# A change to a kernel

A Trainium2 kernel in raw Bass. Each change is traced through the code before it is run; then its result is given, and at the end why.

## The inputs

From the reference program:

~~~python
D_MODEL = 1024
BATCH = 1
SEQ = 128
DEPTH = 2
DEC_BATCH = 1
DEC_SEQ = 512
PAST_LEN = 128
GRID_W = 64
HEAD_DIM = 64
N_RET_HEADS = 8
N_NA_HEADS = 8
RET_WIDTH = N_RET_HEADS * HEAD_DIM
NA_WIDTH = N_NA_HEADS * HEAD_DIM
MIX_WIDTH = RET_WIDTH + NA_WIDTH
IN_WIDTH = 4 * RET_WIDTH + 3 * NA_WIDTH
D_FF = 2816
CONV_W = 3
CHUNK = 128
NA_KH_MAX = 8
NA_KW = 16
NA_QB = 16
NA_KB = 2 * NA_KW
ATTN_QBLOCK = 128
ROPE_BASE = 10000.0
EPS = 1e-6
NEG_INF = -1e9
kernel_name = "hymba_retention_natten_prefix_dit"
_drawn_inputs = setup_inputs
def setup_inputs(seed: int = 0) -> dict:
    key = jax.random.key(seed)
    ks = jax.random.split(key, 24)
    f32 = jnp.float32
    def nrm(k, shape, scale):
        return scale * jax.random.normal(k, shape, f32)
    decay_base = jnp.log(jnp.power(2.0, 5.0 + jnp.arange(N_RET_HEADS, dtype=f32)) - 1.0)
    return {
        'x_prompt': nrm(ks[0], (BATCH, SEQ, D_MODEL), 1.0),
        'x_sample': nrm(ks[1], (DEC_BATCH, DEC_SEQ, D_MODEL), 1.0),
        'c': nrm(ks[2], (DEC_BATCH, D_MODEL), 1.0),
        'cache_na_k': nrm(ks[3], (DEC_BATCH, DEPTH, PAST_LEN, N_NA_HEADS, HEAD_DIM), 1.0),
        'cache_na_v': nrm(ks[4], (DEC_BATCH, DEPTH, PAST_LEN, N_NA_HEADS, HEAD_DIM), 1.0),
        'state_ret_fwd': nrm(ks[5], (DEC_BATCH, DEPTH, N_RET_HEADS, HEAD_DIM, HEAD_DIM), 0.5),
        'state_ret_bwd': nrm(ks[6], (DEC_BATCH, DEPTH, N_RET_HEADS, HEAD_DIM, HEAD_DIM), 0.5),
        'c_ctx': nrm(ks[7], (D_MODEL,), 1.0),
        'ada_w': nrm(ks[8], (DEPTH, D_MODEL, 6 * D_MODEL), 0.5 * D_MODEL ** -0.5),
        'ada_b': nrm(ks[9], (DEPTH, 6 * D_MODEL), 0.02),
        'g_pre_mix': 1.0 + nrm(ks[10], (DEPTH, D_MODEL), 0.05),
        'g_post_mix': 1.0 + nrm(ks[11], (DEPTH, D_MODEL), 0.05),
        'g_pre_ffn': 1.0 + nrm(ks[12], (DEPTH, D_MODEL), 0.05),
        'g_post_ffn': 1.0 + nrm(ks[13], (DEPTH, D_MODEL), 0.05),
        'w_in': nrm(ks[14], (DEPTH, D_MODEL, IN_WIDTH), D_MODEL ** -0.5),
        'ret_decay_fwd': decay_base + nrm(ks[15], (DEPTH, N_RET_HEADS), 0.1),
        'ret_decay_bwd': decay_base + nrm(ks[16], (DEPTH, N_RET_HEADS), 0.1),
        'na_rpb': nrm(ks[17], (DEPTH, N_NA_HEADS, 2 * NA_KH_MAX - 1, 2 * NA_KW - 1), 0.5),
        'w_out': nrm(ks[18], (DEPTH, MIX_WIDTH, D_MODEL), MIX_WIDTH ** -0.5),
        'w_up': nrm(ks[19], (DEPTH, D_MODEL, 2 * D_FF), D_MODEL ** -0.5),
        'conv_w': nrm(ks[20], (DEPTH, CONV_W, 2 * D_FF), CONV_W ** -0.5),
        'conv_b': nrm(ks[21], (DEPTH, 2 * D_FF), 0.02),
        'w_down': nrm(ks[22], (DEPTH, D_FF, D_MODEL), D_FF ** -0.5),
    }
def setup_inputs(seed=0):
    import zlib
    import numpy as np
    out = dict(_drawn_inputs(seed))
    spreads = {}
    factors = {'state_ret_fwd': 8.0, 'state_ret_bwd': 8.0, 'conv_b': 5.187}
    for name, (base, spread) in spreads.items():
        noise = np.random.default_rng([zlib.crc32(name.encode()), seed]).standard_normal(out[name].shape)
        drawn = base * np.exp(spread * noise) if base else spread * noise
        out[name] = jnp.asarray(drawn.astype(out[name].dtype))
    for name, factor in factors.items():
        out[name] = (out[name] * factor).astype(out[name].dtype)
    return out
~~~

## The kernel

This version passes the check below. Parts that the changes do not touch are left out, as marked.

~~~python
from contextlib import ExitStack
import numpy as np
import concourse.bass as bass
from concourse import mybir
F32 = mybir.dt.float32
F32R = mybir.dt.float32r
ACT = mybir.ActivationFunctionType
ALU = mybir.AluOpType
AX = mybir.AxisListType
P = 128
D = 1024
DEPTH = 2
CTX = 128
LAT = 512
TOK = CTX + LAT
NT = TOK // P
TH = 2 * P
# ... lines 18 to 22 left out
HP = H // 2
F = 2816
KD = D // P
KF = F // P
W = 512
NB_IN = 7
W_IN_COL = [0, 1, 2, 3, 6, 5, 4]
B_TOK = 5
# ... lines 31 to 41 left out
ADA_FIRST = 2 * KD
# ... lines 43 to 82 left out
GROUPS = HP + 1
PAIRS = [(g, i) for g in range(GROUPS) for i in range(NQB)]
NPU = len(PAIRS)
# ... lines 86 to 107 left out
def build(nc, t):
    with ExitStack() as ctx:
# ... lines 110 to 117 left out
        ident = sb("ident", [P, P])
# ... lines 119 to 148 left out
        aT_hi = sb("aT_hi", [P, KD, TOK], F32R)
# ... lines 150 to 152 left out
        aT_lo = sb("aT_lo", [P, KD, TOK], F32R)
        with ExitStack() as s:
# ... lines 155 to 159 left out
            sg = sb("sg", [P, NT, W], F32, s)
# ... lines 161 to 191 left out
        bank = [ctx.enter_context(nc.psum_tensor(f"bank{i}", [P, 512], F32)) for i in range(8)]
# ... lines 193 to 232 left out
        kq_T = counted("kq_T", 2 * HP)
# ... lines 234 to 252 left out
        ret_done = counted("ret_done", NT)
        bias_done = counted("bias_done", HP)
        mix_tp = counted("mix_tp", NT + GROUPS)
        mix_hi = counted("mix_hi", NT + GROUPS)
        mix_lo = counted("mix_lo", NT + GROUPS)
        na_s = counted("na_s", 2 * NPU)
        na_m = counted("na_m", 2 * NPU)
        na_e = counted("na_e", 2 * NPU)
        na_t = counted("na_t", NPU)
        na_p = counted("na_p", NPU)
        na_av = counted("na_av", NPU)
# ... lines 264 to 284 left out
        na_v = nc.dram_tensor("na_v", [DEPTH, TOK, W], F32, kind="Internal").ap()
        block = ctx.enter_context(nc.Block())
        def at(s_, layer, n):
            return layer * PER[s_] + (n + PRIME[s_] + LEAD[s_])
# ... lines 289 to 299 left out
        def in_bank(b, tt):
            return (4, 5, 6, 7, 0)[tt] if b >= 3 else (NT * b + tt) % 7
# ... lines 302 to 309 stand in the diff
        RET_BANKS = (1, 2)
        RET_OUT = 3
# ... lines 312 to 318 left out
        def _(sp_):
# ... lines 320 to 330 left out
            for dst, src in [(ident[:], t["ident"]), (x[:, 0, :], t["xp"]),
                             (x[:, 1:3, :], t["xs"][0:2 * P, :].rearrange("(i p) d -> p i d", p=P))]:
                sp_.dma_start(dst, src).then_inc(x_in, 16)
# ... lines 334 to 338 left out
            for dst, src in [(rope[:], t["rope"]), (dist[:], t["dist"]), (qpos[:], t["qpos"]),
                             (kpos[:], t["kpos"]), (masks[:], t["masks"])]:
                sp_.dma_start(dst, src).then_inc(const_in, 16)
            for layer in range(DEPTH):
                lay = slice(layer, layer + 1)
                for dst, src in [(dec[:, 0, :], t["dec_f"][lay].to_broadcast([P, H])),
# ... lines 345 to 348 left out
                    sp_.dma_start(dst, src).then_inc(par_in, 16)
# ... lines 350 to 363 left out
                sp_.wait_ge(ret_done, at(ret_done, layer, NT))
                sp_.dma_start(vt[:, 0].rearrange("p h d -> p (h d)"), na_v[layer, 0:P]).then_inc(v_moved, 16)
                for g in range(NG):
                    p0, tile = (DH * ((g + 1) % 2), (g + 1) // 2) if 0 < g < NG - 1 else (DH * (g // (NG - 1)), NT - 1)
                    sp_.dma_start(vt[p0:p0 + DH, tile].rearrange("p h d -> p (h d)"),
                                  na_v[layer, P:TOK].rearrange("(r g c) n -> g r c n", g=NG, c=CG)[g]).then_inc(v_moved, 16)
                stream(layer, BIAS_ROUND + 3, BIAS_ROUND + 5)
                sp_.wait_ge(kq_T, at(kq_T, layer, HP))
                sp_.dma_start(t["nk"][lay].rearrange("o p (a q) -> (o p) a q", a=HP), kT[:, :, 0:P]).then_inc(kv_out, 16)
                stream(layer, BIAS_ROUND + 5, ROUNDS)
            for tt in range(NT):
                sp_.wait_ge(x_done, DEPTH * 2 * NT + NT + tt + 1)
                dst = t["yp"] if tt == 0 else t["ys"][(tt - 1) * P:tt * P, :]
                sp_.dma_start(dst, x[:, tt, :]).then_inc(y_out, 16)
# ... lines 378 to 382 left out
        def _(pool):
# ... lines 384 to 390 left out
            for layer in range(DEPTH):
# ... lines 392 to 396 left out
                for dst, tt in ((kdc[:], 0), (kdf[:, 0], 2), (kdf[:, 1], 3)):
                    decayed(dst, tt, 0).then_inc(kd_done, 1)
# ... lines 399 to 436 left out
        def toks(tt):
            return slice(tt * P, (tt + 1) * P)
# ... lines 439 to 446 left out
        def blk(ap):
            return ap.rearrange("p (a q) -> p a q", a=4)
# ... lines 449 to 455 left out
        def _(act):
# ... lines 457 to 461 left out
            def split_hi(g, layer):
                s, n = stream_of(g), width(g)
                act.wait_ge(*full(s, layer))
                act.wait_ge(w_used, at(w_used, layer, g - 3))
                act.activation(w_hi[:, g % 4, 0:n], raw[:, s % 4, 0:n], ACT.Copy).then_inc(hi_done, 1)
# ... lines 467 to 473 left out
            def scaled(w, tt, layer):
# ... lines 475 to 478 left out
                act.activation(xn[:, i % 2, :], x[:, tt, :], ACT.Copy, scale=rstd[:, tt:tt + 1]).then_inc(norm_x, 1)
# ... lines 480 to 491 left out
            def high(w, tt, layer):
# ... lines 493 to 495 left out
                act.activation(aT_hi[:, :, toks(tt)], tf[:, i % 2], ACT.Copy).then_inc(norm_hi, 1)
            def decay_factors(layer):
                act.wait_ge(lg_step, at(lg_step, layer, LG_ALL))
                act.wait_ge(par_in, at(par_in, layer, PER[par_in]))
                act.activation(sst[0:DH, 0], st0[0:DH], ACT.Copy)
                act.activation(sst[DH:P, NC - 1], st0[DH:P], ACT.Copy)
# ... lines 502 to 504 left out
            def decay_tables(layer):
                for a in range(HP):
                    for d in range(2):
                        i_ = act.activation(qexp[:, a, d, :], qpos[:, d, :], ACT.Exp, scale=lgp[:, d, a:a + 1])
# ... lines 509 to 519 stand in the diff
            def centred_squares(i, layer):
# ... lines 521 to 529 stand in the diff
                    act.wait_ge(kv_out, at(kv_out, layer, 32))
                    act.wait_ge(v_saved, at(v_saved, layer, 16))
                act.activation(dst[:, a, 0:P], lo[:, 0:P], ACT.Copy, scale=scale)
                for r0, r1, src in ((0, 2, lo[:, P:TH]), (2, ROWS, hi[:, 0:TOK - TH])):
                    if b == B_TOK:
                        out = dst[:, a, P:TOK].rearrange("p (g r c) -> p g r c", g=NG, c=CG)[:, :, r0:r1, :]
                        i_ = act.activation(out, key_order(src), ACT.Copy, scale=scale)
                    else:
                        out = dst[:, a, P:TOK].rearrange("p (j r c) -> p j r c", j=NQB, c=CB)[:, :, r0:r1, :]
                        i_ = act.activation(out, query_order(src), ACT.Copy, scale=scale)
                i_.then_inc(kq_T, 1)
# ... lines 541 to 564 left out
            def turn_ffn(layer):
                for tt in range(NT):
                    tile_squares(0, 1, tt, layer)
                    if tt == 4:
                        split_hi(W_UP0 + 1, layer)
# ... lines 570 to 573 left out
                    if tt == 3:
                        split_hi(W_UP0, layer)
                    row_squares(1, tt, layer)
                    scaled(1, tt, layer)
                split_hi(W_UP0 + 2, layer)
                high(1, NT - 2, layer)
                split_hi(W_UP0 + 3, layer)
                modulate(1, NT - 1, layer)
                high(1, NT - 1, layer)
            def turn_mix(layer):
                split_hi(0, layer + 1)
                split_hi(1, layer + 1)
                for tt in range(NT):
                    if tt == 2:
                        high(0, 0, layer + 1)
                        split_hi(2, layer + 1)
                    tile_squares(1, 1, tt, layer)
                    if tt == 2:
                        split_hi(3, layer + 1)
# ... lines 593 to 607 left out
            for tt in range(NT):
                modulate(0, tt, 0)
                high(0, tt, 0)
                if tt == 0:
                    for g in range(4):
                        split_hi(g, 0)
                if tt + 2 < NT:
                    scaled(0, tt + 2, 0)
            act.wait_ge(const_in, 16 * 5)
            for layer in range(DEPTH):
# ... lines 618 to 627 stand in the diff
                                centred_squares(NC, layer)
                                for i in range(NT):
                                    tt = (i + 1) % NT
                                    act.wait_ge(gn_step, at(gn_step, layer, i + 1))
                                    act.activation(gn[:, 3, tt, :], gn[:, 2, tt, :], ACT.Sqrt, bias=eps[:],
                                                   scale=1.0 / DH).then_inc(gn_std, 1)
# ... lines 634 to 639 stand in the diff
                            act.wait_ge(st_mm, at(st_mm, layer, 1))
                            act.activation(stt[:], bank[ST_BANK][:], ACT.Copy).then_inc(st_done, 1)
                    for tt in range(NT):
# ... lines 643 to 648 left out
                        if b == 3:
                            act.activation(sg[:, tt, :], src, ACT.Silu).then_inc(in_copied, 1)
                            continue
                        dst = vt[:, tt].rearrange("p h d -> p (h d)") if b == 2 else vn[:, tt, :]
                        act.activation(dst, src, ACT.Copy).then_inc(in_copied, 1)
                    split_hi(4 * (b + 1) + 3, layer)
                    if b == 1:
                        decay_factors(layer)
# ... lines 657 to 666 stand in the diff
                        n = width_of(PAIRS[i])
                        for e in range(2):
                            act.wait_ge(na_m, at(na_m, layer, 2 * i + e + 1))
# ... lines 670 to 675 stand in the diff
                        act.wait_ge(na_t, at(na_t, layer, u + 1))
                        if u >= 2:
                            act.wait_ge(na_av, at(na_av, layer, u - 1))
# ... lines 679 to 684 stand in the diff
                    if i >= 6 and i % 4 == 2:
                        g = (i - 6) // 4
                        act.wait_ge(mix_tp, at(mix_tp, layer, NT + g + 1))
                        src = bank[NA_O[g % 2]][:]
                        if g == HP:
                            act.activation(aT_hi[:, HP:KD, 0:P], blk(src), ACT.Copy).then_inc(mix_hi, 1)
                        else:
                            act.activation(query_order(aT_hi[:, HP + g, P:TOK]),
                                           src.rearrange("p (j r c) -> p j r c", j=NQB, c=CB), ACT.Copy).then_inc(mix_hi, 1)
                act.wait_ge(mix_lo, at(mix_lo, layer, NT + GROUPS))
                load_gates(0, gb_mix, layer)
                for g in range(W_OUT0 + 4, W_OUT0 + 7):
                    split_hi(g, layer)
                half_squares(0, 0, layer)
                split_hi(W_OUT0 + 7, layer)
# ... lines 700 to 703 left out
                with act.Fori(0, KF // 2) as j:
# ... lines 705 to 707 left out
                    for c in range(4):
# ... lines 709 to 711 left out
                        act.activation(cv[:, c, 0:TH], bank[c][:, 0:TH], ACT.Identity, bias=bias_, scale=tap(1, c, j, layer))
                        act.activation(cv[:, c, TH:TOK], bank[4 + c][:, 0:TOK - TH], ACT.Identity, bias=bias_,
                                       scale=tap(1, c, j, layer)).then_inc(tap_mid, 1)
                        act.wait_ge(raw_full[c], at(raw_full[c], layer, 16 * (j + (S_UP0 // 4 + 2))))
                        act.activation(w_hi[:, c, :], raw[:, c, :], ACT.Copy).then_inc(hi_done, 1)
# ... lines 717 to 719 left out
                for gi in range(G_DOWN):
                    if 2 <= gi and gi + 2 < G_DOWN:
                        split_hi(W_DOWN0 + gi + 2, layer)
# ... lines 723 to 725 left out
                    for kt in DOWN_KT[n][i]:
# ... lines 727 to 730 left out
                        act.activation(m_hi[:, kt % 4, :], m[:, kt, :], ACT.Copy).then_inc(mhi_done, 1)
# ... lines 732 to 736 left out
        def _(dve):
            def split_lo(g, layer):
                s, n = stream_of(g), width(g)
                dve.wait_ge(hi_done, at(hi_done, layer, g + 1))
                dve.tensor_tensor(w_lo[:, g % 4, 0:n], raw[:, s % 4, 0:n], w_hi[:, g % 4, 0:n].bitcast(F32),
                                  ALU.subtract).then_inc(raw_free[s % 4], 1)
# ... lines 743 to 747 left out
            def ada(col, layer):
                s = stream_ada(col)
                dve.wait_ge(*full(s, layer))
                n = col - ADA_FIRST if col >= ADA_FIRST else col + ADA - ADA_FIRST
                dve.wait_ge(ada_part, at(ada_part, layer, n))
                ada_products(col, raw[:, s % 4, :], s % 4, 0.0 if col < ADA_FIRST else
                             par[:, layer * NPAR + C_AB + col:layer * NPAR + C_AB + col + 1])
# ... lines 755 to 772 left out
            def low(w, tt, layer):
# ... lines 774 to 777 left out
                dve.tensor_tensor(aT_lo[:, :, toks(tt)], tf[:, i % 2], aT_hi[:, :, toks(tt)].bitcast(F32),
                                  ALU.subtract).then_inc(norm_lo, 1)
            def mod_pre(layer, bias_in_place):
                p = layer * NPAR
                if bias_in_place:
                    dve.wait_ge(ada_part, at(ada_part, layer - 1, ADA))
                    dve.wait_ge(*freed(stream_ada(ADA_FIRST - 1), layer - 1))
# ... lines 785 to 874 left out
            def chunk_state(s, layer):
# ... lines 876 to 879 left out
                parts = [(slice(0, DH), s - 1, s), (slice(DH, P), NC - s, NC - 1 - s)]
# ... lines 881 to 890 left out
            def weigh_scores(c, layer):
                for e in range(2):
# ... lines 893 to 897 left out
                    dve.tensor_tensor(pr[:, c % 2, e], blk(bank[RET_BANKS[e]][:]), dtab[:, e],
                                      ALU.mult).then_inc(ret_p, 1)
            def retention_block(layer):
                split_lo(16, layer)
                chunk_state(1, layer)
                split_lo(17, layer)
                decay_queries(0, layer)
                chunk_state(2, layer)
                split_lo(18, layer)
# ... lines 907 to 909 left out
                split_lo(19, layer)
                weigh_scores(1, layer)
            def retention(layer):
                for c in range(3):
                    split_lo(20 + c, layer)
# ... lines 915 to 918 left out
                    if c:
                        ada(ADA_FIRST + 5 + c, layer)
                split_lo(23, layer)
                centre(3, layer)
                for col in range(ADA_FIRST + 8, ADA_FIRST + 11):
                    ada(col, layer)
                centre(NC, layer)
                group_sums(layer)
                split_lo(24, layer)
            def centre(i, layer):
# ... lines 929 to 932 left out
                dve.wait_ge(gn_sum, at(gn_sum, layer, 2 * i + 1))
                dve.tensor_scalar(gn[:, 1, tt, :], gn[:, 0, tt, :], -1.0 / DH, None, ALU.mult).then_inc(gn_sum, 1)
# ... lines 935 to 940 stand in the diff
                    dve.wait_ge(gn_sq, at(gn_sq, layer, i + 1))
                    dve.tensor_reduce(gn[:, 2, tt, :], tm[:, tt, :].rearrange("p (h d) -> p h d", h=H), AX.X,
                                      ALU.add).then_inc(gn_step, 1)
            def group_norm(layer):
                for i in range(NT):
# ... lines 946 to 954 left out
                    dve.tensor_tensor(sg[:, tt, :], vt[:, tt].rearrange("p h d -> p (h d)"), sg[:, tt, :], ALU.mult).then_inc(ret_done, 1)
# ... lines 956 to 970 left out
            def turn_ffn(layer):
                for tt in range(NT):
                    post_tile(0, tt, layer)
                    if tt == 3:
                        split_lo(W_UP0, layer)
                    if tt >= 2:
                        low(1, tt - 2, layer)
                    if tt == 4:
                        split_lo(W_UP0 + 1, layer)
# ... lines 980 to 982 left out
                split_lo(W_UP0 + 2, layer)
                low(1, NT - 2, layer)
                split_lo(W_UP0 + 3, layer)
                modulate(1, NT - 1, layer)
                low(1, NT - 1, layer)
            def turn_mix(layer):
                mod_pre(layer + 1, True)
                split_lo(0, layer + 1)
                split_lo(1, layer + 1)
                for tt in range(NT):
                    if tt == 2:
                        low(0, 0, layer + 1)
                        split_lo(2, layer + 1)
# ... lines 996 to 1028 left out
            for tt in range(NT):
# ... lines 1030 to 1032 left out
                if tt == 0:
                    split_lo(0, 0)
                low(0, tt, 0)
                if tt == 0:
                    for g in range(1, 4):
                        split_lo(g, 0)
# ... lines 1039 to 1041 left out
            for layer in range(DEPTH):
# ... lines 1043 to 1048 left out
                split_lo(4, layer)
                split_lo(5, layer)
                rotate(0, (3, 4), layer)
                split_lo(6, layer)
                split_lo(7, layer)
                split_lo(8, layer)
                ada(ADA_FIRST, layer)
                ada(ADA_FIRST + 1, layer)
                split_lo(9, layer)
                decays(layer)
                split_lo(10, layer)
                rotate(1, range(NT), layer)
                split_lo(11, layer)
                for q in (0, 2):
                    split_lo(12 + q, layer)
                    split_lo(13 + q, layer)
                    ada(ADA_FIRST + q + 2, layer)
                    ada(ADA_FIRST + q + 3, layer)
                retention_block(layer)
                retention(layer)
                split_lo(25, layer)
                group_norm(layer)
                for g in range(26, 31):
                    if g in (26, 27, 29, 30):
                        col = ADA_FIRST + 11 + 2 * (g - 26 - g // 29)
# ... lines 1074 to 1085 stand in the diff
                        if g < HP and jb == 0:
                            dve.wait_ge(bias_done, at(bias_done, layer, g + 1))
                        dve.wait_ge(na_s, at(na_s, layer, 2 * i + 2))
                        if i >= 2:
                            dve.wait_ge(na_t, at(na_t, layer, i - 1))
                        for e in range(2):
                            src, n = bank[NA_S[i % 2][e]], width_of(PAIRS[i])
                            if g == HP:
                                dve.tensor_reduce(nmax[:, i % 2, e:e + 1], src[:, 0:P], AX.X, ALU.max,
                                                  negate=True).then_inc(na_m, 1)
                            else:
# ... lines 1097 to 1104 stand in the diff
                        times_gain(2 * KD, C_PM, 0.0, layer).then_inc(mod_done, 1)
                    if i >= 5 and i % 4 == 1:
# ... lines 1107 to 1111 left out
                        if g >= 2:
                            dve.wait_ge(mix_tp, at(mix_tp, layer, NT + g - 1))
# ... lines 1114 to 1116 left out
                    if i >= 6 and i % 4 == 2:
                        g = (i - 6) // 4
                        dve.wait_ge(mix_hi, at(mix_hi, layer, NT + g + 1))
                        src = bank[NA_O[g % 2]][:]
                        if g == HP:
                            dve.tensor_tensor(aT_lo[:, HP:KD, 0:P], blk(src), aT_hi[:, HP:KD, 0:P].bitcast(F32),
                                              ALU.subtract).then_inc(mix_lo, 1)
                        else:
                            dve.tensor_tensor(query_order(aT_lo[:, HP + g, P:TOK]),
                                              src.rearrange("p (j r c) -> p j r c", j=NQB, c=CB),
                                              query_order(aT_hi[:, HP + g, P:TOK].bitcast(F32)),
                                              ALU.subtract).then_inc(mix_lo, 1)
                for g, n in ((0, 3), (1, 3), (2, 2)):
                    split_lo(W_OUT0 + 4 + g, layer)
                    for col in range(ADA_MIX + 3 * g, ADA_MIX + 3 * g + n):
                        ada(col, layer)
# ... lines 1133 to 1135 left out
                split_lo(W_OUT0 + 7, layer)
                turn_ffn(layer)
                with dve.Fori(0, KF // 2) as j:
                    for c in range(4):
                        t_ = cv[:, c, :]
                        dve.wait_ge(tap_mid, at(tap_mid, layer, 4 * j + c + 1))
                        for lo, ps_, n in ((0, bank[c], CTX - 1), (CTX, bank[c], TH - CTX), (TH, bank[4 + c], TOK - TH - 1)):
                            dve.scalar_tensor_tensor(t_[:, lo + 1:lo + 1 + n], ps_[:, lo - (TH if lo >= TH else 0):lo - (TH if lo >= TH else 0) + n], tap(0, c, j, layer),
                                                     t_[:, lo + 1:lo + 1 + n], ALU.mult, ALU.add).then_inc(tap_left, 1)
                        dve.wait_ge(tap_left, at(tap_left, layer, 12 * j + 3 * c + 3))
                        for lo, ps_, n in ((1, bank[c], CTX - 1), (CTX + 1, bank[c], TH - CTX - 1), (TH, bank[4 + c], TOK - TH)):
                            i_ = dve.scalar_tensor_tensor(t_[:, lo - 1:lo - 1 + n], ps_[:, lo - (TH if lo >= TH else 0):lo - (TH if lo >= TH else 0) + n], tap(2, c, j, layer),
                                                          t_[:, lo - 1:lo - 1 + n], ALU.mult, ALU.add)
                        i_.then_inc(conv_done, 1)
                        dve.wait_ge(hi_done, at(hi_done, layer, 4 * j + (W_UP0 + 4 + c + 1)))
                        dve.tensor_tensor(w_lo[:, c, :], raw[:, c, :], w_hi[:, c, :].bitcast(F32),
                                          ALU.subtract).then_inc(raw_free[c], 1)
# ... lines 1153 to 1157 left out
                for gi in range(G_DOWN):
# ... lines 1159 to 1166 left out
                    for kt in DOWN_KT[n][i]:
# ... lines 1168 to 1171 left out
                        dve.tensor_tensor(m_lo[:, kt % 4, :], m[:, kt, :], m_hi[:, kt % 4, :].bitcast(F32),
                                          ALU.subtract).then_inc(mlo_done, 1)
# ... lines 1174 to 1179 left out
        def _(pe):
# ... lines 1181 to 1212 left out
            def first_block(tt, layer):
                pe.wait_ge(norm_lo, at(norm_lo, layer, tt + 1))
                for q in range(4):
                    if tt == 0:
                        pe.wait_ge(*freed(stream_of(q), layer))
                    for kk in range(2):
                        k = 2 * q + kk
                        i_ = mm3(bank[tt][:], aT_hi[:, k, toks(tt)], aT_lo[:, k, toks(tt)],
# ... lines 1221 to 1226 left out
            def qk_transposes(b, tts, layer):
                pe.wait_ge(rope_done, at(rope_done, layer, NT * b + max(tts[-1] + 1, 4)))
                for tt in tts:
                    n = NT * qk_blocks.index(b) + tt
# ... lines 1231 to 1233 left out
                    for a in range(HP):
                        i_ = pe.transpose(out[:, a * P:(a + 1) * P], tm[:, tt, a * P:(a + 1) * P], ident[:])
                    i_.then_inc(qk_tp, 1)
            def bank_free(b, tt, layer):
# ... lines 1238 to 1246 left out
                if tt < 2 and b - 2 in qk_blocks:
                    pe.wait_ge(qk_T, at(qk_T, layer, NT * qk_blocks.index(b - 2) + NT))
# ... lines 1249 to 1255 left out
            def kq_granule(b, a, layer):
                g, j = 4 * b + a, HP * (b - B_TOK) + a
# ... lines 1258 to 1260 left out
                    if j == 2:
                        pe.wait_ge(ret_p, at(ret_p, layer, 2 * NT))
# ... lines 1263 to 1270 stand in the diff
                        pe.matmul(out, wl, aT_hi[:, k, tok], start=k == 0, stop=False)
                    for out, tok in outs:
                        pe.matmul(out, wh, aT_lo[:, k, tok], start=False, stop=False)
                    for out, tok in outs:
                        i_ = pe.matmul(out, wh, aT_hi[:, k, tok], start=False, stop=k == KD - 1)
                i_.then_inc(w_used, 1)
            def in_granule(b, q, layer):
                g = 4 * b + q
                pe.wait_ge(*freed(stream_of(g), layer))
                for tt in range(NT):
                    if q == 0:
                        bank_free(b, tt, layer)
                    out, tok = bank[in_bank(b, tt)], slice(tt * P, (tt + 1) * P)
                    for kk in range(2):
                        k = 2 * q + kk
                        i_ = mm3(out[:], aT_hi[:, k, tok], aT_lo[:, k, tok],
# ... lines 1287 to 1292 left out
            def ret_scores(c, layer):
                tok = slice(P + P * c, 2 * P + P * c) if c < NC else slice(0, P)
# ... lines 1295 to 1298 left out
                for a in range(HP):
                    for e in range(2):
                        part = slice(DH * e, DH * (e + 1))
# ... lines 1302 to 1318 left out
            def ret_values(c, layer):
# ... lines 1320 to 1326 left out
                for h in range(H):
                    hs, a = halves[h]
                    part = slice(hs, hs + DH)
# ... lines 1330 to 1334 left out
            def ret_ctx_states(layer):
                pe.wait_ge(in_copied, at(in_copied, layer, NT))
                pe.wait_ge(kd_done, at(kd_done, layer, 4))
                for d in range(2):
                    for h in range(H):
                        kd = tm[:, 0, :].rearrange("p (h d) -> p h d", h=H) if d else kdc[:]
# ... lines 1341 to 1349 stand in the diff
                outs = [bank[i] for i in NA_S[u % 2]]
                rows = [slice(DH * e, DH * (e + 1)) for e in range(2)]
                if g == HP:
                    for e in range(2):
                        pe.matmul(outs[e][:, 0:P], qT[rows[e], jb, 0:P], kT[rows[e], jb, 0:P],
                                  start=True, stop=True).then_inc(na_s, 1)
                    return
                _, n = keys_of(jb)
                g0 = max(2 * jb - 1, 0)
                c_loc, c_ctx = (0, n) if jb == 0 else (P, 0)
                q_ = [qT[rows[e], g, P + P * jb:2 * P + P * jb] for e in range(2)]
                for e in range(2):
                    pe.matmul(outs[e][:, c_ctx:c_ctx + P], q_[e], ctx_kT[rows[e], g, :], start=True, stop=True)
                for e in range(2):
                    pe.matmul(outs[e][:, c_loc:c_loc + n], q_[e], kT[rows[e], g, P + DH * g0:P + DH * g0 + n],
                              start=True, stop=True).then_inc(na_s, 1)
            def na_transposes(u, layer):
# ... lines 1367 to 1369 left out
                for e in range(2):
                    for i, (c0, p0, n, tile) in enumerate(spans_of(PAIRS[u])):
                        i_ = pe.transpose(bank[NA_T[e]][:, i * P:(i + 1) * P], sp[:, u % 2, e, c0 - p0:c0 - p0 + P], ident[:])
                i_.then_inc(na_t, 1)
            def na_values(u, layer):
                g, jb = PAIRS[u]
                pe.wait_ge(na_p, at(na_p, layer, u + 1))
                if jb == 0 and g >= 2:
                    pe.wait_ge(mix_lo, at(mix_lo, layer, NT + g - 1))
                spans = spans_of(PAIRS[u])
                for e in range(2):
                    h = 2 * (jb if g == HP else g) + e
                    out = bank[NA_O[g % 2]][:, (2 * jb + e) * DH:(2 * jb + e + 1) * DH]
                    for i, (c0, p0, n, tile) in enumerate(spans):
# ... lines 1384 to 1387 left out
            def na_outputs(g, layer):
                pe.wait_ge(na_n, at(na_n, layer, g + 1))
                for i in range(NQB):
                    i_ = pe.transpose(bank[NA_O[g % 2]][:, i * P:(i + 1) * P], nao[:, g % 2, i * P:(i + 1) * P], ident[:])
                i_.then_inc(mix_tp, 1)
            def second_half(tt, qs, layer):
                tok = toks(tt)
# ... lines 1395 to 1412 left out
            def up_product(c, halves_, k, last):
                wh, wl = w_hi[:, c, k * P:(k + 1) * P], w_lo[:, c, k * P:(k + 1) * P]
                outs = [(bank[c + 4 * i][:, 0:(TH, TOK - TH)[i]], slice(TH * i, (TH, TOK)[i])) for i in halves_]
                for out, tok in outs:
                    pe.matmul(out, wl, aT_hi[:, k, tok], start=k == 0, stop=False)
                for out, tok in outs:
                    pe.matmul(out, wh, aT_lo[:, k, tok], start=False, stop=False)
                for out, tok in outs:
                    i_ = pe.matmul(out, wh, aT_hi[:, k, tok], start=False, stop=k == KD - 1)
# ... lines 1422 to 1432 left out
            for layer in range(DEPTH):
                for b in range(1, B_TOK):
                    in_granule(b, 0, layer)
                    post = b - 1 in qk_blocks
# ... lines 1437 to 1466 left out
                for b in range(B_TOK, NB_IN):
                    for a in range(HP):
# ... lines 1469 to 1497 stand in the diff
                    g = W_OUT0 + q
                    pe.wait_ge(*freed(stream_of(g), layer))
                    if q == 2:
                        pe.wait_ge(mix_lo, at(mix_lo, layer, NT + GROUPS))
                    for tt in range(NT):
                        tok = slice(tt * P, (tt + 1) * P)
                        for kk in range(2):
                            k = 2 * q + kk
                            i_ = mm3(bank[tt][:], aT_hi[:, k, tok], aT_lo[:, k, tok],
# ... lines 1507 to 1537 left out
                for n in range(2):
# ... lines 1539 to 1545 left out
                    def down_tile(i, tt):
                        kts = DOWN_KT[n][i]
                        for kk, kt in enumerate(kts):
                            q = kt % 4
                            tok = slice(tt * P, (tt + 1) * P)
# ... lines 1551 to 1670 left out
~~~

## The check

Each version is built for the chip and then run in the instruction-level simulator with its race detector on. The run must end, and the outputs must be finite and agree with the reference within bounds. A version can fail by a data race, a semaphore race, a deadlock, NaN or inf, wrong values, a read of memory that it has not written, or a refusal by the build. The simulator fills memory that was never written with NaN and refuses most reads of bytes that still belong to an earlier tile.

## Change 1, to the kernel above

~~~diff
--- before.py
+++ after.py
@@ -302,8 +302,9 @@
         def qk_bank(b, tt):
             return in_bank(b, 3) if tt % 2 else 7
         qk_blocks = [0, 1]
-        MIX_BANKS = [4, 5, 6, 7, 4]
-        KQ_BANKS = [(4, 5), (6, 7), (0, 1), (2, 3)]
+        MIX_TILES = (1, 2, 3, 4, 0)
+        MIX_BANKS = [6, 7, 7, 7, 7]
+        KQ_BANKS = [(4, 5), (6, 7), (0, 1), (2, 3), (4, 5), (0, 1), (2, 3), (6, 7)]
         NA_S = [(0, 1), (2, 3)]
         NA_T = (4, 5)
         NA_O = (6, 7)
@@ -509,11 +510,11 @@
                 i_.then_inc(qexp_done, 1)
                 act.wait_ge(dt_lin, at(dt_lin, layer, 3))
                 act.activation(dtab[:], dtab[:], ACT.Exp).then_inc(dt_exp, 1)
-            def qk_evac(b, layer):
+            def qk_evac(b, tts, layer):
                 dst, scale = (kT, 1.0) if b else (qT, SCALE)
-                if layer:
+                if layer and tts[0] == 0:
                     act.wait_ge(kv_out, at(kv_out, layer - 1, 48))
-                for tt in range(NT):
+                for tt in tts:
                     act.wait_ge(qk_tp, at(qk_tp, layer, NT * qk_blocks.index(b) + tt + 1))
                     act.activation(dst[:, :, tt * P:(tt + 1) * P], blk(bank[qk_bank(b, tt)][:]), ACT.Copy,
                                    scale=scale).then_inc(qk_T, 1)
@@ -521,9 +522,13 @@
                 tt = (i + 1) % NT
                 act.wait_ge(gn_read, at(gn_read, layer, i + 1))
                 act.activation(tm[:, tt, :], vt[:, tt].rearrange("p h d -> p (h d)"), ACT.Square).then_inc(gn_sq, 1)
+            def mix_high(ns, layer):
+                for n in ns:
+                    act.wait_ge(mix_tp, at(mix_tp, layer, n + 1))
+                    act.activation(aT_hi[:, 0:HP, toks(MIX_TILES[n])], blk(bank[MIX_BANKS[n]][:]), ACT.Copy).then_inc(mix_hi, 1)
             def kq_evac(b, a, layer):
                 j = HP * (b - B_TOK) + a
-                lo, hi = (bank[i] for i in KQ_BANKS[j % 4])
+                lo, hi = (bank[i] for i in KQ_BANKS[j])
                 dst, scale = (kT, 1.0) if b == B_TOK else (qT, SCALE)
                 act.wait_ge(w_used, at(w_used, layer, 4 * b + a + 1))
                 if b == B_TOK and a == 0:
@@ -618,10 +623,8 @@
                 act.wait_ge(lg_step, at(lg_step, layer, LG_ABS))
                 act.activation(lgt[:, 2, :], lgt[:, 1, :], ACT.Exp, scale=-1.0).then_inc(lg_exp, 1)
                 for b in range(NB_IN):
-                    if b - 1 in qk_blocks:
-                        qk_evac(b - 1, layer)
                     if b >= B_TOK:
-                        for q in range(4):
+                        for q in range(4 if b == B_TOK else 3):
                             kq_evac(b, q, layer)
                             split_hi(4 * (b + 1) + q, layer)
                             if b == B_TOK and q == 0:
@@ -634,6 +637,8 @@
                         continue
                     for q in range(3):
                         split_hi(4 * (b + 1) + q, layer)
+                        if b - 1 in qk_blocks:
+                            qk_evac(b - 1, ((0, 1), (2, 3), (4,))[q], layer)
                         if b == 2 and q == 1:
                             decay_tables(layer)
                         if b == 3 and q == 0:
@@ -657,10 +662,6 @@
                     if b == 4:
                         for i in range(NC):
                             centred_squares(i, layer)
-                for tt in range(NT):
-                    act.wait_ge(mix_tp, at(mix_tp, layer, tt + 1))
-                    act.activation(aT_hi[:, 0:HP, tt * P:(tt + 1) * P], blk(bank[MIX_BANKS[tt]][:]),
-                                   ACT.Copy).then_inc(mix_hi, 1)
                 for i in range(NPU + 3):
                     if i < NPU:
                         g, jb = PAIRS[i]
@@ -670,6 +671,8 @@
                             src, scale = (bank[NA_S[i % 2][e]][:, 0:P], 1.0) if g == HP else (sp[:, i % 2, e, 0:n], -1.0)
                             act.activation(sp[:, i % 2, e, 0:n], src, ACT.Exp, bias=nmax[:, i % 2, e:e + 1], scale=scale,
                                            accum_out=esum[:, g % 2, 2 * jb + e:2 * jb + e + 1]).then_inc(na_e, 1)
+                    if i == 0:
+                        kq_evac(NB_IN - 1, 3, layer)
                     if 1 <= i < NPU + 1:
                         u = i - 1
                         n = P * len(spans_of(PAIRS[u]))
@@ -679,6 +682,10 @@
                         for e in range(2):
                             e_ = act.activation(pt[:, u % 2, e, 0:n], bank[NA_T[e]][:, 0:n], ACT.Copy)
                         e_.then_inc(na_p, 1)
+                    if 1 <= i <= 4:
+                        mix_high((0, 1) if i == 1 else (i,), layer)
+                    if i == 4:
+                        split_hi(31, layer)
                     if i == 18:
                         act.wait_ge(mod_done, at(mod_done, layer, MOD_ALL - 1))
                         store_gates(0, layer)
@@ -935,6 +942,12 @@
                 dve.wait_ge(gn_sum, at(gn_sum, layer, 2 * i + 2))
                 dve.tensor_tensor(vt[:, tt], o, gn[:, 1, tt, :].unsqueeze(2).to_broadcast([P, H, DH]),
                                   ALU.add).then_inc(gn_read, 1)
+            def mix_low(ns, layer):
+                for n in ns:
+                    dve.wait_ge(mix_hi, at(mix_hi, layer, n + 1))
+                    dst = (slice(None), slice(0, HP), toks(MIX_TILES[n]))
+                    dve.tensor_tensor(aT_lo[dst], blk(bank[MIX_BANKS[n]][:]), aT_hi[dst].bitcast(F32),
+                                      ALU.subtract).then_inc(mix_lo, 1)
             def group_sums(layer):
                 for i in range(NT):
                     tt = (i + 1) % NT
@@ -1074,12 +1087,6 @@
                         ada(col, layer)
                         ada(col + 1, layer)
                     split_lo(g, layer)
-                split_lo(31, layer)
-                for tt in range(NT):
-                    dve.wait_ge(mix_hi, at(mix_hi, layer, tt + 1))
-                    dst = (slice(None), slice(0, HP), slice(tt * P, (tt + 1) * P))
-                    dve.tensor_tensor(aT_lo[dst], blk(bank[MIX_BANKS[tt]][:]), aT_hi[dst].bitcast(F32),
-                                      ALU.subtract).then_inc(mix_lo, 1)
                 for i in range(NPU + 3):
                     if i < NPU:
                         g, jb = PAIRS[i]
@@ -1097,8 +1104,12 @@
                                 c0 = keys_of(jb)[0]
                                 dve.tensor_tensor_reduce(sp[:, i % 2, e, 0:n], src[:, 0:n], bias[:, 2 * g + e, c0:c0 + n],
                                                          -1.0, BIG, ALU.add, ALU.min, nmax[:, i % 2, e:e + 1]).then_inc(na_m, 1)
-                    if i in (3, 5, 7, 9, 11):
-                        ada(ADA_FIRST + 19 + (i - 3) // 2, layer)
+                    if 1 <= i <= 4:
+                        mix_low((0, 1) if i == 1 else (i,), layer)
+                    if i == 5:
+                        split_lo(31, layer)
+                    if i in (6, 8, 10, 12, 13):
+                        ada(ADA_FIRST + 16 + (i + 1) // 2, layer)
                     if i == 14:
                         dve.wait_ge(*freed(stream_ada(ADA_MIX - 1), layer))
                         times_gain(4 * KD, C_GF, 1.0, layer).then_inc(mod_done, 1)
@@ -1263,8 +1274,8 @@
                 elif j == 3:
                     pe.wait_ge(gn_read, at(gn_read, layer, NT))
                 else:
-                    pe.wait_ge(kq_T, at(kq_T, layer, j - 3))
-                outs = [(bank[KQ_BANKS[j % 4][i]][:, 0:n], slice(TH * i, TH * i + n)) for i, n in enumerate((TH, TOK - TH))]
+                    pe.wait_ge(kq_T, at(kq_T, layer, j - 3 if j == 4 else j - 2 if j < 7 else 2))
+                outs = [(bank[KQ_BANKS[j][i]][:, 0:n], slice(TH * i, TH * i + n)) for i, n in enumerate((TH, TOK - TH))]
                 for k in range(KD):
                     wh, wl = w_hi[:, g % 4, k * P:(k + 1) * P], w_lo[:, g % 4, k * P:(k + 1) * P]
                     for out, tok in outs:
@@ -1341,9 +1352,22 @@
                         i_ = pe.matmul(bank[ST_BANK][DH * d:DH * (d + 1), h * DH:(h + 1) * DH], kd[:, h, :],
                                        vt[:, 0, h, 0:DH], start=True, stop=True)
                 i_.then_inc(st_mm, 1)
+            def mix_transposes(ns, layer):
+                for n in ns:
+                    tt = MIX_TILES[n]
+                    pe.wait_ge(ret_done, at(ret_done, layer, n + 1))
+                    if n < 2:
+                        pe.wait_ge(kq_T, at(kq_T, layer, 8))
+                    else:
+                        pe.wait_ge(mix_lo, at(mix_lo, layer, n))
+                    for a in range(HP):
+                        i_ = pe.transpose(bank[MIX_BANKS[n]][:, a * P:(a + 1) * P], sg[:, tt, a * P:(a + 1) * P], ident[:])
+                    i_.then_inc(mix_tp, 1)
             def na_scores(u, layer):
                 g, jb = PAIRS[u]
-                if u >= 2:
+                if u < 2:
+                    pe.wait_ge(kq_T, at(kq_T, layer, 6 + u))
+                else:
                     pe.wait_ge(na_m, at(na_m, layer, 2 * u - 2))
                 if u >= 2 and PAIRS[u - 2][0] == HP:
                     pe.wait_ge(na_e, at(na_e, layer, 2 * u - 2))
@@ -1469,29 +1493,21 @@
                         kq_granule(b, a, layer)
                         if b == B_TOK and a == 0:
                             ret_values(NC, layer)
-                for tt in range(NT):
-                    if tt == 0:
-                        pe.wait_ge(kq_T, at(kq_T, layer, 6))
-                    if tt == 4:
-                        pe.wait_ge(mix_lo, at(mix_lo, layer, 1))
-                    for a in range(HP):
-                        i_ = pe.transpose(bank[MIX_BANKS[tt]][:, a * P:(a + 1) * P], sg[:, tt, a * P:(a + 1) * P], ident[:])
-                    i_.then_inc(mix_tp, 1)
+                        if b > B_TOK and a == 2:
+                            na_scores(0, layer)
                 for i in range(NPU + 3):
-                    if i < NPU:
-                        if i == 0:
-                            pe.wait_ge(kq_T, at(kq_T, layer, 7))
-                        if i == 1:
-                            pe.wait_ge(kq_T, at(kq_T, layer, 8))
+                    if 1 <= i < NPU:
                         na_scores(i, layer)
                     if i == 2:
                         pe.wait_ge(v_moved, at(v_moved, layer, PER[v_moved]))
                     if 1 <= i < NPU + 1:
-                        if i == 1:
-                            pe.wait_ge(mix_lo, at(mix_lo, layer, NT))
                         na_transposes(i - 1, layer)
                     if 2 <= i < NPU + 2:
+                        if i == 2 or i == 6:
+                            pe.wait_ge(mix_lo, at(mix_lo, layer, 1 if i == 2 else NT))
                         na_values(i - 2, layer)
+                    if 1 <= i <= 4:
+                        mix_transposes((0, 1) if i == 1 else (i,), layer)
                     if i >= 6 and i % 4 == 2:
                         na_outputs((i - 6) // 4, layer)
                 for q in range(4):
~~~

### Trace

1. The diff, in order.
   - Bank tables: `MIX_TILES` is new, `MIX_BANKS` becomes 6,7,7,7,7, and `KQ_BANKS` is spelled out for eight j.
   - `qk_evac` takes `tts`. ACT gains `mix_high`, and `kq_evac` indexes `KQ_BANKS[j]`.
   - ACT's input loop: q/k evacuation is spread over the q loop, and b=6 runs only q 0..2. The old mix loop goes. `kq_evac(6,3)`, `mix_high` and `split_hi(31)` move into the NA loop.
   - DVE: `mix_low` is new, `split_lo(31)` moves to i=5, and five `ada` calls move.
   - PE: new `kq_T` thresholds, `mix_transposes`, `na_scores(0)` ahead of the last granule, and `mix_lo` waits at i=2 and i=6.

2. Bank recycling in `kq_granule`. `kq_T` reaches n when evacuation j=n-1 is done.
   - j=4 takes banks (4,5), last used by j=0. It waits for 1.
   - j=5 takes (0,1), last used by j=2. It waits for 5-2=3.
   - j=6 takes (2,3), last used by j=3. It waits for 4.
   - j=7 takes (6,7), last used by j=1. It waits for 2.
   Every threshold equals previous j plus one, so the table and the waits agree.

3. Is `na_scores(0)` too early, placed between granules j=6 and j=7? It writes banks 0,1, last held by j=5, and u=0 waits for `kq_T` 6, which is that evacuation. It reads qT pair 0 (j=4) and kT pair 0 (j=0), both below 6. u=1 writes banks 2,3 (j=6) and waits for 7. qT pair 3 comes from j=7 and is first read at u=12, long after PE's wait for `kq_T` 8 at i=1. `ctx_kT` has its producer in lines left out; no printed wait for it is removed, since the old block waited only on `kq_T` and `mix_lo`.

4. Does `kq_evac(6,3)` behind the first exps make a circle? ACT at i=0 waits for `na_m` 1 and 2. DVE gives them after `na_s` 2, and PE issues that before granule 27. DVE reaches i=0 after `split_lo(30)`, which needs `split_hi(30)`, which needs `w_used` 27, that is granule 26. Granule 27 uses `split_hi(27)` from ACT's b=5 pass and `split_lo(27)`, before DVE's i=0. Nothing points back.

5. Mix tiles on PE.
   - i=1, n=0 and 1, banks 6 and 7: wait for `kq_T` 8, so j=7 has left both.
   - i=2, n=2, bank 7: waits for `mix_lo` 2, so tile n=1 has been read by ACT and then by DVE.
   - i=3 and i=4 wait for 3 and 4.
   DVE waits for `mix_hi` n+1 before reading the bank, so the ACT and DVE reads are apart. The Trainium skill's PSUM page counts two engines in one bank and quadrant as a collision even when both read; these waits keep them serial.

6. Who uses banks 6 and 7 next? `na_values(0)` at i=2 writes bank 6 after `mix_lo` 1. u=4 is the first in bank 7, issued at i=6 after `mix_lo` 5. Group 2 still waits for NT+1. `na_transposes(0)` lost its `mix_lo` NT wait, but banks 4,5 no longer hold mix tiles. Their last tenant was j=4, needing `kq_T` 5, and PE has already waited for 7.

7. Circle test of the interleave.
   - i=1: PE does scores 1, transposes 0 (from ACT's i=0 exps), then mix 0 and 1. ACT does exps, `pt` for u=0, then `mix_high`. DVE does maxima, then `mix_low`. Each consumer's input is issued earlier on its producer's queue.
   - i=2: `na_values(0)` needs `mix_lo` 1 from DVE i=1, and mix 2 needs `mix_lo` 2 from the same trip.
   - i=4: mix 4 needs `mix_lo` 4 from DVE i=3. DVE i=4 gives 5, which PE wants at i=6.
   - Last trips: group counts NT+g+1 start at i=6, after the five tiles on both ACT and DVE, so the counters keep their meaning.

8. Can aT be overwritten while still read? `mix_high` writes `aT_hi[:, 0:HP, ...]`, the moving operand of granule 27. It waits for `mix_tp`, on a transpose issued after that granule, and the Trainium skill's TensorE page states that matmuls complete in program order. `kq_T` 8 says the same. The tiles go in the order 1,2,3,4,0. The order in `group_norm` is left out, but all of `group_norm` precedes `split_lo(26)` on DVE, and PE needed that product for granule 26. All `sg` tiles are therefore ready whatever the order.

9. Weight slot 31. `split_hi(31)` at ACT i=4 waits for `w_used` 28, met by granule 27. `split_lo(31)` at DVE i=5 waits for `hi_done` 32. It still precedes the ada columns: i=6,8,10,12,13 give 16+(i+1)//2 = 19,20,21,22,23, all before i=14. The order of `raw_free` is unchanged.
   Could the SP queue need `raw_free` from 31 before it issues the `v_moved` copies that PE awaits at i=2? Those copies precede rounds BIAS_ROUND+3 and +4, and only then comes the SP wait for `kq_T` HP, fitting the time of granule 23. The round constants are left out, but nothing printed puts slot 31's release before them.

10. `qk_evac` spreading, b=1 and 2. `split_hi(4(b+1)+q)` needs granule 4b+q. The evacuations of tiles (0,1), (2,3) and (4) then need granules (b,0), (b,1) and (b,2) at most. ACT split the high halves of PE's weights for the whole of block b in its pass b-1, so a stalled evacuation cannot keep those from it. Transposing tile 4 presumably needs tile 2 out of bank 7; that would lock only if PE issued it before granule (b,1). The call sites are left out, and the `tts` argument with `max(tts[-1] + 1, 4)` points to tile 4 as a later group. `bank_free` at b+1 wants `qk_T` NT, delivered after granule (b,2). The `kv_out` wait stays on the first group.

11. Does ending the NA wait on all mix tiles expose other data? DVE now writes `sp` before the mix transposes have read `sg`. `sg` is a named allocation of the mix scope, and no printed line overlays it. `na_values` still reads `vt` only after `v_moved`. The output projection for q=0,1 reads mix tiles covered by `mix_lo` NT at i=6, and q=2 waits for all.

12. Weighing. Bank reuse, counters, weight order and the interleave all close. What remains is unseen: PE's call sites for the q/k transposes and the SP round numbers, either of which could only cause a hang. The riskiest new access is bank 7, taken four times in a row by mix tiles and then by group 1; `pe.wait_ge(mix_lo, at(mix_lo, layer, n))` and the i=6 wait for NT close it. The forecast is that the version passes.

Verdict before the run: it passes the check (chance of passing: 86 in 100).

### Result

The version passed the check.

## Why change 1 passed

A near version failed with a data race:

~~~text
RaceCondition: Single-core race (core 0)
WRITE(aT_hi) without proper synchronization with prior op READ(aT_hi) which is PE instruction #1221, but this WRITE is only synchronized with PE instructions through #1212.
Prior Instruction I-6205 :  PE Matmult out=[dt.float32@bank2_set:[[512, 128], [1, 256]]] in=[dt.float32r@aT_hi_set:[[5120, 128], [1, 256]], dt.float32r@w_hi_set+2048:[[4096, 128], [1, 128]]] start_tensor_calc=False stop_tensor_calc=False tile_size=(128, 128) tile_position=(0, 0) 
[cut]
~~~

From that version to this one (the hunks that bear on the fault; 6 others are left out):

~~~diff
--- before.py
+++ after.py
@@ -625,9 +625,7 @@
                 for b in range(NB_IN):
                     if b >= B_TOK:
-                        for q in range(4):
+                        for q in range(4 if b == B_TOK else 3):
                             kq_evac(b, q, layer)
                             split_hi(4 * (b + 1) + q, layer)
-                            if b > B_TOK and q:
-                                mix_high((0, 1) if q == 1 else (2, 3) if q == 2 else (4,), layer)
                             if b == B_TOK and q == 0:
                                 centred_squares(NC, layer)
@@ -683,4 +683,8 @@
                             e_ = act.activation(pt[:, u % 2, e, 0:n], bank[NA_T[e]][:, 0:n], ACT.Copy)
                         e_.then_inc(na_p, 1)
+                    if 1 <= i <= 4:
+                        mix_high((0, 1) if i == 1 else (i,), layer)
+                    if i == 4:
+                        split_hi(31, layer)
                     if i == 18:
                         act.wait_ge(mod_done, at(mod_done, layer, MOD_ALL - 1))
@@ -1354,7 +1358,7 @@
                     pe.wait_ge(ret_done, at(ret_done, layer, n + 1))
                     if n < 2:
-                        pe.wait_ge(kq_T, at(kq_T, layer, 2))
+                        pe.wait_ge(kq_T, at(kq_T, layer, 8))
                     else:
-                        pe.wait_ge(mix_lo, at(mix_lo, layer, n - 1))
+                        pe.wait_ge(mix_lo, at(mix_lo, layer, n))
                     for a in range(HP):
                         i_ = pe.transpose(bank[MIX_BANKS[n]][:, a * P:(a + 1) * P], sg[:, tt, a * P:(a + 1) * P], ident[:])
@@ -1488,20 +1494,19 @@
                         if b == B_TOK and a == 0:
                             ret_values(NC, layer)
-                        if b > B_TOK and a:
-                            mix_transposes((0, 1) if a == 1 else (2, 3) if a == 2 else (4,), layer)
+                        if b > B_TOK and a == 2:
+                            na_scores(0, layer)
                 for i in range(NPU + 3):
-                    if i < NPU:
-                        if i < 2:
-                            pe.wait_ge(kq_T, at(kq_T, layer, 6 + i))
+                    if 1 <= i < NPU:
                         na_scores(i, layer)
                     if i == 2:
                         pe.wait_ge(v_moved, at(v_moved, layer, PER[v_moved]))
-                        pe.wait_ge(mix_lo, at(mix_lo, layer, NT))
                     if 1 <= i < NPU + 1:
-                        if i == 1:
-                            pe.wait_ge(kq_T, at(kq_T, layer, 8))
                         na_transposes(i - 1, layer)
                     if 2 <= i < NPU + 2:
+                        if i == 2 or i == 6:
+                            pe.wait_ge(mix_lo, at(mix_lo, layer, 1 if i == 2 else NT))
                         na_values(i - 2, layer)
+                    if 1 <= i <= 4:
+                        mix_transposes((0, 1) if i == 1 else (i,), layer)
                     if i >= 6 and i % 4 == 2:
                         na_outputs((i - 6) // 4, layer)
~~~

The easiest place to break it is the in-place overwrite of `aT_hi[:, 0:HP, toks(MIX_TILES[n])]` by `mix_high`, because the k/q granules still stream those columns as moving operands. The write's link to PE is `act.wait_ge(mix_tp, at(mix_tp, layer, n + 1))`, so it covers only PE work up to that transpose.

Here `mix_transposes` stands in the NA loop under `if 1 <= i <= 4`, after the granule loop. Its first two tiles also wait for `kq_T` 8, and ACT gives that only after `w_used` for the last granule. The Trainium skill's TensorE page adds that matmuls complete in program order, so the transpose's increment covers every earlier granule.

The near version called `mix_transposes((0, 1) ...)` after granule a=1 of the last block, waiting only for `ret_done` and `kq_T` 2, neither of which covers granules 26 and 27, and ran `mix_high` at q=1. The message names a read of `aT_hi` at columns 0 to 255 into `bank2`, with `w_hi` at offset 2048. That is slot 2 and banks (2, 3), so granule 26, j=6, at k=0. The write is synchronized only through #1212 and the read is #1221. The writer is likely the `mix_high` of n=0, token tile 1, columns 128 to 255. The rule comes from the message: a write must be ordered after each earlier read of the same bytes.

On a chip. No chip run of this version is shown, and a pass in the simulator leaves that open.

The trace in hindsight. The forecast was right. Step 8 decided it: it names granule 27's read of `aT_hi` and the `mix_tp` wait on a transpose issued after it, which is what the near version lacked. Step 12 ranked bank 7 as the riskiest access instead. Its waits do hold, but the near run failed on `aT_hi`.

Recounted: `kq_T` thresholds 1, 3, 4, 2; `w_used` 27 for `split_hi(30)` and 28 for `split_hi(31)`; ada columns 19 to 23; `mix_lo` 5 from DVE at i=4.

Steps 9 and 10 rested on left-out stream rounds and transpose call sites, and step 11 on unseen `sg` overlays. The pass settles all three for the checker. Step 12's claim that the unseen parts "could only cause a hang" was a guess.

To carry over. When an in-place write to a matmul operand is moved among the granules that read it, find the last PE instruction that its semaphore wait covers and check that every granule reading those columns was issued before it.
